# A change to a kernel

A Trainium2 kernel in raw Bass. Each change is traced through the code before it is run; then its result is given, and at the end why.

## The inputs

From the reference program:

~~~python
D_MODEL = 1024
BATCH = 1
SEQ = 128
DEPTH = 2
DEC_BATCH = 1
DEC_SEQ = 512
PAST_LEN = 128
GRID_W = 64
HEAD_DIM = 64
N_HEADS_A = 8
N_KV_HEADS = 2
Q_PER_KV = N_HEADS_A // N_KV_HEADS
N_HEADS_R = 8
D_ATTN = N_HEADS_A * HEAD_DIM
D_KV = N_KV_HEADS * HEAD_DIM
D_RWKV = N_HEADS_R * HEAD_DIM
WINDOW = 128
BLOCK = 128
ROPE_BASE = 10000.0
DECAY_RANK = 64
ICLR_RANK = 64
GATE_RANK = 128
CONV_W = 3
DECAY_SCALE = 0.606531
GN_EPS = 64e-5
N_KEYS = 128
N_EXPERTS = N_KEYS * N_KEYS
PEER_HEADS = 8
PEER_TOPK = 16
D_QUERY = 256
HALF_Q = D_QUERY // 2
PEER_CHUNK = 128
N_MOD = 6
EPS = 1e-6
NEG_INF = -1e30
D_IN = D_ATTN + 2 * D_KV + 3 * D_RWKV + 2 * DECAY_RANK + 2 * ICLR_RANK + GATE_RANK
kernel_name = "hybrid_dit_swa_rwkv7_peer_step"
~~~

## The kernel

This version passes the check below. Parts that the changes do not touch are left out, as marked.

~~~python
from contextlib import ExitStack, contextmanager
import numpy as np
import concourse.bass as bass
from concourse import mybir
F32 = mybir.dt.float32
F32R = mybir.dt.float32r
BF16 = mybir.dt.bfloat16
U32 = mybir.dt.uint32
ALU = mybir.AluOpType
ACT = mybir.ActivationFunctionType
AX = mybir.AxisListType
P = 128
D = 1024
KB = D // P
CTX, LAT = 128, 512
T = CTX + LAT
TILES = T // P
# ... lines 18 to 20 left out
HEADS = 8
# ... lines 22 to 29 left out
TOPK = 16
# ... lines 31 to 38 left out
FIRST_SEM = 110
# ... lines 40 to 59 left out
    def __init__(self, eng, sem, base=0):
        self.eng, self.sem, self.base, self.n = eng, sem, base, 0
# ... lines 62 to 69 left out
def bcast(ap, axis, n):
    ap = ap.unsqueeze(axis)
    shape = list(ap.shape)
    shape[axis] = n
    return ap.broadcast_to(shape)
def load_constants(nc, s):
    with ExitStack() as mem:
        cond = mem.enter_context(nc.sbuf_tensor("cond", [P, KB, 2], F32))
        tanh_c = mem.enter_context(nc.sbuf_tensor("tanh_c", [P, KB, 2], F32))
        with stage(nc, "c_loaded", "c_tanh", "c_chain") as (block, loaded, tanhed, chain):
# ... lines 80 to 90 left out
            def _(dve):
# ... lines 92 to 94 left out
                link(nc.vector.tensor_scalar(tanh_c[:], tanh_c[:], 0.5, 0.5, ALU.mult, ALU.add))
                link(nc.vector.tensor_tensor(cond[:], cond[:], tanh_c[:], ALU.mult))
                link(nc.vector.tensor_copy(s.silu_parts[:, :, 0:2], cond[:]))
                nc.vector.tensor_tensor(s.silu_parts[:, :, 2:4], cond[:], s.silu_parts[:, :, 0:2].bitcast(F32),
                                        ALU.subtract)
def modulation(nc, s, layer):
    CH = 4
    N = 48 // CH
    W = CH * P
    U = 3
    with ExitStack() as mem:
# ... lines 106 to 110 left out
        ps_t = mem.enter_context(nc.psum_tensor("mod_ps_t", [P, 48 * 4], F32))
        with stage(nc, "mod_pv", *["mod_w%d" % u for u in range(U)], "mod_hi", "mod_split", "mod_done", "mod_rows", "mod_turned",
# ... lines 113 to 143 left out
            def _(pe):
# ... lines 145 to 155 left out
                def turn(n, u):
                    pe.wait_ge(rows_ready, n + U + 1)
                    for c in range(CH):
                        last = nc.tensor.matmul(ps_t[:, bass.ds(n * (4 * CH) + 4 * c, 4)],
# ... lines 160 to 171 left out
            def _(dve):
                link = Chain(dve, chain)
                dve.sem_inc(split, U)
                with dve.Fori(0, N // U) as i:
                    for u in range(U):
                        dve.wait_ge(hi_ready, i * U + u + 1)
                        nc.vector.tensor_tensor(w_lo[:, u], w[:, u], w_hi[:, u].bitcast(F32),
                                                ALU.subtract).then_inc(split, 1)
                dve.wait_ge(pv_loaded, 16)
                dve.wait_ge(turned, N + U)
                parts = ps_t[:].rearrange("p (b h c) -> p b h c", h=2, c=2)
                link(nc.vector.tensor_tensor(s.mod[:], parts[:, :, 1, :], bcast(s.pvs("b_mod"), 2, 2), ALU.add))
                link(nc.vector.tensor_tensor(s.mod[:], s.mod[:], parts[:, :, 0, :], ALU.add))
                for gain, norm, scale in ((s.gain1, "norm1", KB), (s.gain2, "norm2", 4 * KB)):
                    link(nc.vector.tensor_scalar(gain[:], s.mod[:, scale:scale + KB, :], 1.0, None, ALU.add))
                    link(nc.vector.tensor_tensor(gain[:], gain[:], bcast(s.pvs(norm), 2, 2), ALU.mult))
def rms_modulate(nc, s, name, gain, shift, hi, lo):
    with ExitStack() as mem:
# ... lines 190 to 193 left out
        with stage(nc, name + "_sq_ready", name + "_summed", name + "_ms", name + "_root", name + "_h_ready",
# ... lines 195 to 216 left out
            def _(dve):
                link = Chain(dve, chain)
                dve.wait_ge(summed, KB)
                nc.vector.tensor_scalar(r[:].rearrange("p (q n) -> p q n", q=2), ps[:, :, 0:HALF],
                                        1.0 / D, EPS, ALU.mult, ALU.add).then_inc(ms_ready, 1)
# ... lines 222 to 224 left out
                def low_part(kb):
                    dve.wait_ge(hi_ready, kb + 1)
                    split.append(link.mark(nc.vector.tensor_tensor(lo[:, kb], h[:, kb % 3], hi[:, kb].bitcast(F32),
                                                                   ALU.subtract)))
                for kb in range(KB):
# ... lines 230 to 232 left out
                    for c, a, b in SEGMENTS:
                        last = nc.vector.tensor_scalar(h[:, kb % 3, a:b], h[:, kb % 3, a:b], gain[:, kb, c:c + 1],
                                                       s.mod[:, shift + kb, c:c + 1], ALU.mult, ALU.add)
# ... lines 236 to 246 left out
def project(nc, s, name, layer, first_block, n_blocks, unroll, hi, lo, evacuate, scores=None):
    U = unroll
    with ExitStack() as mem:
# ... lines 250 to 254 left out
        with stage(nc, *[name + "_loaded%d" % u for u in range(U)], name + "_hi_ready", name + "_split",
# ... lines 256 to 284 left out
            def _(dve):
# ... lines 286 to 288 left out
                def low_parts(i):
                    for u in range(U):
                        dve.wait_ge(hi_ready, i * U + u + 1)
                        nc.vector.tensor_tensor(w_lo[:, u], raw[:, u], w_hi[:, u].bitcast(F32),
                                                ALU.subtract).then_inc(split, 1)
# ... lines 294 to 322 left out
def head_norm(nc, s, name, blocks, n_blocks, piece, mean_scale, eps, finish):
# ... lines 324 to 327 left out
    with ExitStack() as mem:
        sq = mem.enter_context(nc.sbuf_tensor(name + "_sq", [P, cols], F32))
        ps = mem.enter_context(nc.psum_tensor(name + "_ps", [P, pieces, 512], F32))
        with stage(nc, name + "_sq_ready", name + "_summed", name + "_ms", name + "_root", name + "_chain") as \
# ... lines 332 to 351 left out
            def _(dve):
                link = Chain(dve, chain)
                for g in range(G):
                    dve.wait_ge(summed, g + 1)
                    nc.vector.tensor_scalar(part(sq, g).rearrange("p (n c) -> p n c", n=GP),
                                            ps[:, g * GP:(g + 1) * GP, 0:piece], mean_scale, eps, ALU.mult,
                                            ALU.add).then_inc(ms_ready, 1)
# ... lines 359 to 368 left out
def attention(nc, s, layer):
# ... lines 370 to 374 left out
    with ExitStack() as mem:
        def sb(name, shape):
            return mem.enter_context(nc.sbuf_tensor("at_" + name, shape, F32))
# ... lines 378 to 384 left out
        with mem.enter_context(ExitStack()) as inner:
            ps = inner.enter_context(nc.psum_tensor("rope_ps", [P, 5, LAT], F32))
            ps_v = inner.enter_context(nc.psum_tensor("rope_psv", [P, 2, 4 * P], F32))
            with stage(nc, "rope_loaded", "rope_kv_out", "rope_rotated", "rope_v_ready", "rope_cos",
# ... lines 389 to 410 left out
                def _(pool):
                    pool.wait_ge(loaded, 64)
                    pool.wait_ge(rotated, 1)
                    nc.gpsimd.tensor_tensor(s.z[:, 3:5, CTX:T], s.z[:, 3:5, CTX:T], bcast(rope[:, 0], 1, 2),
# ... lines 415 to 423 left out
                def _(dve):
# ... lines 425 to 431 left out
                    link(nc.vector.tensor_tensor(rot[:], ps[:], bcast(rope[:, 1], 1, 5), ALU.mult))
                    link(nc.vector.tensor_tensor(s.z[:, 0:3, CTX:T], s.z[:, 0:3, CTX:T], bcast(rope[:, 0], 1, 3),
                                                 ALU.mult))
                    dve.wait_ge(cos_done, 1)
                    link(nc.vector.tensor_tensor(s.z[:, 0:5, CTX:T], s.z[:, 0:5, CTX:T], rot[:], ALU.add))
# ... lines 437 to 444 left out
        top = sb("top", [P, HEADS])
# ... lines 446 to 448 left out
        ps_t = mem.enter_context(nc.psum_tensor("at_ps_t", [P, 2, 4 * P], F32))
        ps_o = mem.enter_context(nc.psum_tensor("at_ps_o", [P, 4, P], F32))
        head_halves = (slice(0, 4), slice(4, 8))
        with nc.Fori(0, TILES) as m:
            with stage(nc, "at_mask", "at_staged", "at_scores", "at_masked", "at_top", "at_exp",
# ... lines 454 to 468 left out
                def _(pe):
# ... lines 470 to 479 left out
                    for h in range(HEADS):
# ... lines 481 to 483 left out
                        for k in range(4):
                            last = nc.tensor.transpose(ps_t[:, h % 2, k * P:(k + 1) * P],
# ... lines 486 to 491 left out
                def _(dve):
# ... lines 493 to 497 left out
                    for n, hs in enumerate(head_halves):
                        for h in range(hs.start, hs.stop):
                            dve.wait_ge(scores, h + 1)
                            nc.vector.tensor_tensor_reduce(sm[:, h, :], ps_s[:, h % 2, :], mask[:], 1.0,
                                                           s.pvs("sink")[:, h:h + 1], ALU.add, ALU.max,
# ... lines 503 to 505 left out
                        nc.vector.tensor_tensor(sink_e[:, hs], s.pvs("sink")[:, hs], top[:, hs],
                                                ALU.add).then_inc(top_ready, 1)
                    for n, hs in enumerate(head_halves):
                        dve.wait_ge(exped, (n + 1) * (HEADS // 2 + 1))
                        link(nc.vector.tensor_tensor(den[:, hs], den[:, hs], sink_e[:, hs], ALU.add))
# ... lines 511 to 517 left out
                def _(act):
# ... lines 519 to 524 left out
                    for h in range(HEADS):
# ... lines 526 to 528 left out
                        nc.scalar.activation(pt[:, h % 2, :], ps_t[:, h % 2, :], ACT.Copy).then_inc(pt_taken, 1)
def rwkv_prepare(nc, s, layer, kmod1, cum):
# ... lines 531 to 533 left out
    with stage(nc, "conv_chain", "conv_x_out") as (block, chain, x_out):
# ... lines 535 to 539 left out
        def _(dve):
            with dve.Fori(0, 4) as i:
# ... lines 542 to 548 left out
                for src, dst, tap in blocks:
                    for _, a, e in SEGMENTS:
                        last = nc.vector.scalar_tensor_tensor(dst[:, :, a + 1:e], src[:, :, a:e - 1], tap[0],
                                                              dst[:, :, a + 1:e], ALU.mult, ALU.add)
                link(last)
                for src, dst, tap in blocks:
                    for _, a, e in SEGMENTS:
                        last = nc.vector.scalar_tensor_tensor(dst[:, :, a:e - 1], src[:, :, a + 1:e], tap[2],
                                                              dst[:, :, a:e - 1], ALU.mult, ALU.add)
                link(last)
    with ExitStack() as mem:
        ps = mem.enter_context(nc.psum_tensor("bonus_ps", [P, 8, 512], F32))
        with stage(nc, "bonus_ready", "bonus_summed", "bonus_chain") as (block, ready, summed, chain):
            @block.vector
            def _(dve):
                link = Chain(dve, chain)
                link(nc.vector.tensor_tensor(y, rkv[:, 0:4, :], rkv[:, 4:8, :], ALU.mult))
                nc.vector.tensor_tensor(y, y, bcast(s.pvs("r_k"), 2, T), ALU.mult).then_inc(ready, 1)
                nc.vector.tensor_tensor(kk, rkv[:, 4:8, :], bcast(s.pvs("k_k"), 2, T), ALU.mult)
# ... lines 568 to 577 left out
    with ExitStack() as mem:
# ... lines 579 to 583 left out
        with stage(nc, "rate_loaded", "rate_done", "rate_tanh", "rate_small", "rate_chain", "rate_wd", "rate_running",
# ... lines 585 to 641 left out
            def _(dve):
# ... lines 643 to 645 left out
                link(nc.vector.tensor_scalar(one_ka[:], s.pvs("k_a"), -1.0, 1.0, ALU.mult, ALU.add))
                for d in range(2):
                    a = kka[:, 4 * d:4 * d + 4, :]
                    dve.wait_ge(tanhed, 4 * d + 4)
                    link(nc.vector.tensor_scalar(a, a, 0.5, 0.5, ALU.mult, ALU.add))
                    for b in range(4):
                        last = nc.vector.tensor_scalar(kmod[d][:, b, :], a[:, b, :], s.pvs("k_a")[:, b:b + 1],
                                                       one_ka[:, b:b + 1], ALU.mult, ALU.add)
# ... lines 654 to 659 left out
                for d in range(2):
# ... lines 661 to 663 left out
                    link(nc.vector.tensor_scalar(c, c, 0.5, 0.5, ALU.mult, ALU.add))
                    for n in range(4 * d, 4 * d + 4):
                        flat = cum[:, n].rearrange("p c t -> p (c t)")
                        flat = flat if d == 0 else flat[:, ::-1]
                        last = nc.vector.tensor_tensor_scan(flat, running[:].rearrange("p c t -> p (c t)"), flat, 0.0,
                                                            ALU.mult, ALU.add)
class Stream:
    pass
def rwkv_stream(nc, s, w, d):
# ... lines 673 to 688 left out
    st.M, st.MT, st.X, st.a_tok, st.q1 = (blocks(home[n]) for n in ("M", "MT", "X", "a_tok", "q1"))
    st.nb, st.kt = blocks(home["nb"]), blocks(home["kt"])
    st.za, st.zq = st.PT0, st.PT1
    st.rr = channels(home["X"])
# ... lines 693 to 700 left out
    st.mask = lambda k: bcast(mask(k), 1, HEADS)
    st.mask4 = lambda k: bcast(bcast(mask(k), 1, RB), 1, 2)
    st.ident = bcast(w.ident2[:], 1, HEADS)
# ... lines 704 to 706 left out
def rwkv_scan(nc, s, w, layer):
# ... lines 708 to 713 left out
    with stage(nc, *["r%d_%s" % (d, n) for d in range(2) for n in names]) as (block, *sems):
# ... lines 715 to 730 left out
        def _(act):
# ... lines 732 to 749 left out
            def take_x(st, i, lv):
                act.wait_ge(st.e["x_done"], 5 * i + lv)
                nc.scalar.activation(st.X, st.ps[:, 0, :].rearrange("p (j v) -> p j v", v=CHUNK),
# ... lines 753 to 813 left out
        def _(dve):
# ... lines 815 to 829 left out
            def update(st, i, lv):
                e = st.e
                if lv < LEVELS - 1:
                    dve.wait_ge(e["mx_done"], 4 * i + lv)
                    dve.wait_ge(e["m_ready"], 5 * i + lv)
                    v.tensor_tensor(st.M, st.M, st.ps[:, 2, :].rearrange("p (j t) -> p j t", t=CHUNK),
                                    ALU.subtract).then_inc(e["m_ready"], 1)
                dve.wait_ge(e["mtx_done"], 5 * i + lv)
                dve.wait_ge(e["mt_ready"], 6 * i + lv)
                v.tensor_tensor(st.MT, st.MT, st.ps[:, 3, :].rearrange("p (j t) -> p j t", t=CHUNK),
                                ALU.subtract).then_inc(e["mt_ready"], 1)
# ... lines 841 to 846 left out
            for i in range(TILES):
# ... lines 848 to 855 left out
                for st in streams:
                    dve.wait_ge(st.e["prod_taken"], 5 * i + 3)
                    v.tensor_tensor(st.M, st.M, st.ident, ALU.add).then_inc(st.e["m_ready"], 1)
# ... lines 859 to 861 left out
                for st, at in zip(streams, marks):
                    dve.wait_ge(st.e["chain"], at)
                    v.tensor_tensor(st.MT, st.MT, st.ident, ALU.add).then_inc(st.e["mt_ready"], 1)
# ... lines 865 to 876 left out
                for st in streams:
                    dve.wait_ge(st.e["r_done"], i + 1)
                    v.tensor_tensor(st.rr.rearrange("p b (c t) -> p c b t", c=2),
                                    st.ps[:, 1:3, 0:256].rearrange("p c (b t) -> p c b t", b=RB),
                                    st.rT.rearrange("p b (c t) -> p c b t", c=2), ALU.add).then_inc(st.e["r_taken"], 1)
                for st in streams:
# ... lines 883 to 888 left out
                    v.tensor_tensor(y_of(st, i), st.ps[:, 1:3, 0:256].rearrange("p c (b t) -> p c b t", b=RB),
                                    y_of(st, i), ALU.add).then_inc(st.e["y0_taken"], 1)
                for n in range(2):
                    marks = []
                    for st, link in zip(streams, links):
# ... lines 894 to 902 left out
                        marks.append(link.mark(v.tensor_tensor(st.sum, st.ps[:, 3 * c, 0:256], now, ALU.add)))
                    for at, st, link in zip(marks, streams, links):
# ... lines 905 to 908 left out
                        v.tensor_tensor(st.state[1 - n], st.ps[:, 1, 0:256], st.sum, ALU.add).then_inc(st.e["chain"], 1)
                        link.n += 1
                    for st, link in zip(streams, links):
# ... lines 912 to 916 left out
                        else:
                            v.tensor_tensor(new, new, bcast(st.WC[:, i % 2, c], 2, CHUNK),
                                            ALU.mult).then_inc(st.e["st_ready"], 1)
                for st in streams:
# ... lines 921 to 923 left out
                    v.tensor_tensor(y_of(st, i), st.ps[:, 2, :].rearrange("p (c b t) -> p c b t", c=2, b=RB),
                                    y_of(st, i), ALU.add).then_inc(st.e["ys_taken"], 1)
        @block.tensor
        def _(pe):
# ... lines 928 to 958 left out
            for i in range(TILES):
# ... lines 960 to 991 left out
                for lv in range(1, LEVELS):
# ... lines 993 to 999 left out
                    for st in streams:
# ... lines 1001 to 1005 left out
                        if lv < LEVELS - 1:
                            chunk_product(st, 2, st.MT, st.X).then_inc(e["mx_done"], 1)
                        chunk_product(st, 3, st.X, st.MT).then_inc(e["mtx_done"], 1)
# ... lines 1009 to 1054 left out
def rwkv(nc, s, layer):
    with ExitStack() as mem:
        def sb(name, *shape):
            return mem.enter_context(nc.sbuf_tensor("rw_" + name, [P, *shape], F32))
# ... lines 1059 to 1062 left out
        with ExitStack() as work:
            def wb(name, *shape):
                return work.enter_context(nc.sbuf_tensor("rw_" + name, [P, *shape], F32))
# ... lines 1066 to 1072 left out
            for d in range(2):
# ... lines 1074 to 1081 left out
                for name in ("LT", "PT0", "PT1", "M", "MT", "X", "a_tok", "q1"):
# ... lines 1083 to 1094 left out
def rwkv_finish(nc, s, layer):
# ... lines 1096 to 1098 left out
    with ExitStack() as mem:
        ps = mem.enter_context(nc.psum_tensor("mean_ps", [P, 8, 512], F32))
        s.bonus_back, s.x_back = (nc.alloc_semaphore(n, num=FIRST_SEM - 2 + k) for k, n in enumerate(("bonus_back", "x_back")))
        with stage(nc, "mean_done") as (block, done):
# ... lines 1103 to 1112 left out
            def _(dve):
                dve.wait_ge(done, 1)
                yq = y.rearrange("p b (q n) -> p (b q) n", q=2)
                nc.vector.scalar_tensor_tensor(yq, ps[:, :, 0:HALF], -1.0 / HD, yq, ALU.mult, ALU.add)
    def affine(dve, link):
        for b in range(RB):
            last = nc.vector.tensor_scalar(y[:, b, :], y[:, b, :], s.pvs("ln_g")[:, b:b + 1],
                                           s.pvs("ln_b")[:, b:b + 1], ALU.mult, ALU.add)
        link(last)
        dve.wait_ge(s.bonus_back, 16)
        link(nc.vector.tensor_tensor(y, y, bonus, ALU.add))
    head_norm(nc, s, "gn", y.rearrange("p b t -> p (b t)"), 4, HALF, 1.0 / HD, GN_EPS, affine)
    with ExitStack() as mem:
        g2 = mem.enter_context(nc.sbuf_tensor("gate_w", [P, D_R], F32))
        ps = mem.enter_context(nc.psum_tensor("gate_ps", [P, 8, 512], F32))
        with stage(nc, "gate_loaded", "gate_tanh", "gate_ready", "gate_done") as (block, loaded, tanhed, ready, done):
# ... lines 1129 to 1144 left out
            def _(dve):
                dve.wait_ge(tanhed, 1)
                nc.vector.tensor_scalar(gd, gd, 0.5, 0.5, ALU.mult, ALU.add).then_inc(ready, 1)
# ... lines 1148 to 1154 left out
def split_mix(nc, s, hi, lo):
    with stage(nc, "mix_hi") as (block, hi_ready):
# ... lines 1157 to 1161 left out
        def _(dve):
            for b in range(KB):
                dve.wait_ge(hi_ready, b + 1)
                nc.vector.tensor_tensor(lo[:, b], s.mix[:, b], hi[:, b].bitcast(F32), ALU.subtract)
# ... lines 1166 to 1171 left out
def add_gated(nc, s, name, y, gate):
    with stage(nc, name + "_chain") as (block, chain):
        @block.vector
        def _(dve):
            for b in range(KB):
                for c, lo, hi in SEGMENTS:
                    nc.vector.scalar_tensor_tensor(s.x[:, b, lo:hi], y[:, b, lo:hi], s.mod[:, gate + b, c:c + 1],
                                                   s.x[:, b, lo:hi], ALU.mult, ALU.add)
def query_scores(nc, s, layer, hi, lo, best, best_f):
    with ExitStack() as mem:
# ... lines 1182 to 1188 left out
        s.x_away = nc.alloc_semaphore("x_away", num=FIRST_SEM - 2)
        with stage(nc, "keys_loaded") as (block, loaded):
            @block.sync
            def _(sp):
                sp.dma_start(s.d["x_spill"], s.x[:]).then_inc(s.x_away, 16)
# ... lines 1194 to 1205 left out
                last.then_inc(sc_done, 1)
        def take(dve, i, sc_done, sc_taken, chain):
            v, counted = nc.vector, Chain(dve, chain, i * 8)
            def link(ins=None):
                if ins is not None:
                    counted(ins)
                v.memset(idle[:], 0.0)
            for u in range(2):
                dve.wait_ge(sc_done, i * 2 + 2 + u + 1)
                v.tensor_copy(sc[:], ps[:, u, 0:TILES, :]).then_inc(sc_taken, 1)
                dve.wait_ge(sc_taken, i * 2 + 2 + u + 1)
                link()
                for m in range(TILES):
                    last = v.max(val[:, m, 0:8], sc[:, m, :])
                link(last)
                for m in range(TILES):
                    v.max_index(idx[:, m, 0:8], val[:, m, 0:8], sc[:, m, :])
                    last = v.match_replace(sc[:, m, :], val[:, m, 0:8], sc[:, m, :], MIN_F32)
                link(last)
                for m in range(TILES):
                    last = v.max(val[:, m, 8:16], sc[:, m, :])
                link(last)
                for m in range(TILES):
                    last = v.max_index(idx[:, m, 8:16], val[:, m, 8:16], sc[:, m, :])
                link(last)
                row = bass.ds(i * 2 + u, 1)
                v.tensor_copy(best[:, :, row, :].rearrange("p m a k -> p m (a k)"), val[:])
                v.tensor_copy(best_f[:, :, row, :].rearrange("p m a k -> p m (a k)"), idx[:])
        project(nc, s, "qry", layer, IN_BLOCKS + OUT_BLOCKS, Q_BLOCKS, 2, hi, lo, evacuate,
                (multiply, take))
def experts_first(nc, s, layer, hi, lo, best, best_f):
    H, K = HEADS, TOPK
    B, S, N = 4, 2, 16
    LEAD, ROWS = 6, 3
    CHUNKS = P // N
    TURN = ROWS * CHUNKS
    PIECE = 16
    with ExitStack() as mem:
        def sb(name, shape, dt=F32):
# ... lines 1245 to 1265 stand in the diff
        names = ["u_in0", "u_in1", "u_in2", "u_in3", "u_hi", "u_split", "a_done", "gelu", "a_out0", "a_out1", "iota_in",
                 "chain", "exp_in", "exped", "chosen", "turned", "copied", "hot", "oni", "onj", "grid_ps", "taken",
                 "stored0", "stored1"]
        with stage(nc, *["ef_" + n for n in names]) as (block, *sems):
            e = dict(zip(names, sems))
            u_in, a_out, stored = [e["u_in%d" % k] for k in range(4)], (e["a_out0"], e["a_out1"]), (e["stored0"], e["stored1"])
            @block.sync
            def _(sp):
                def load(r):
                    if r < N_KEYS:
                        if r >= 4:
                            sp.wait_ge(e["u_split"], r - 3)
                        sp.dma_start(u_raw[:, r % 4], s.d["expert_u"][bass.ds(layer * N_KEYS + r, 1)]
                                     .rearrange("a p k n -> p (a k) n")).then_inc(u_in[r % 4], 16)
                def store(r):
                    sp.wait_ge(e["gelu"], r + 1)
                    sp.dma_start(s.d["act_spill"][r], act_e[:, r % 2]).then_inc(a_out[r % 2], 16)
                def put(m, half, i):
                    sp.wait_ge(e["taken"], S + m * (P // B) + (half + 1) * (P // B // 2))
# ... lines 1285 to 1290 stand in the diff
                    load(r + 4)
                    store(r)
                for m in range(TILES):
                    for c in range(CHUNKS):
                        for j in range(ROWS):
                            r = LEAD + m * TURN + c * ROWS + j
                            load(r + 4)
                            if j < 2 and c >= 4:
                                put(m, 0, 2 * (c - 4) + j)
                            if j < 2 and c < 4 and m:
                                put(m - 1, 1, 2 * c + j)
                            store(r)
                for i in range(P // PIECE):
                    put(TILES - 1, 1, i)
                for r in range(LEAD + TILES * TURN, N_KEYS):
                    store(r)
                for k in range(2):
                    sp.wait_ge(a_out[k], 16 * N_KEYS // 2)
                    sp.wait_ge(stored[k], 16 * TILES * P // PIECE + 1)
            def tokens_of(c, n, u):
                return one_hot[:, c, n, :, u * B:(u + 1) * B].rearrange("p k t -> p t k")
            @block.tensor
            def _(pe):
                def row(m, at, blocks):
                    k = at % 2
                    if blocks[0] == 0:
                        pe.wait_ge(e["u_split"], m * TURN + at + 1)
                        if at >= 2:
                            pe.wait_ge(e["gelu"], m * TURN + at - 1)
                    for kb in blocks:
                        last = matmul_split(nc, ps_a[:, k], u_hi[:, k, kb], u_lo[:, k, kb], hi[:, kb], lo[:, kb],
                                            kb == 0, kb == KB - 1)
                    if blocks[-1] == KB - 1:
                        last.then_inc(e["a_done"], 1)
                def group(m, n):
                    u = n % S
                    pe.wait_ge(e["oni"], m * (P // B) + (n + 1 + B))
# ... lines 1328 to 1335 stand in the diff
                    for n in range(3):
                        last = nc.tensor.transpose(ps_t[:, n, :], ghk[:, n, :], s.ident[:])
                    last.then_inc(e["turned"], 1)
                def tile(m, more):
                    for c in range(CHUNKS):
                        at, n = LEAD + c * ROWS, c * B
                        if c == CHUNKS - 1 and more:
                            turn(m + 1)
                        row(m, at, range(0, 6))
                        group(m, n)
                        row(m, at, range(6, 8))
                        row(m, at + 1, range(0, 4))
                        group(m, n + 1)
                        row(m, at + 1, range(4, 8))
                        row(m, at + 2, range(0, 2))
                        group(m, n + 2)
                        row(m, at + 2, range(2, 8))
                        group(m, n + 3)
                pe.sem_inc(e["grid_ps"], S)
                for at in range(LEAD):
                    row(0, at, range(KB))
                turn(0)
                with pe.Fori(0, TILES - 1) as m:
                    tile(m, True)
                tile(TILES - 1, False)
                for at in range(LEAD + TILES * TURN, N_KEYS):
                    row(0, at, range(KB))
            @block.scalar
            def _(act):
                def high(m, at):
                    act.wait_ge(u_in[at % 4], m * (TURN // 4 * 16) + (at // 4 + 1) * 16)
                    if at >= 2:
                        act.wait_ge(e["a_done"], m * TURN + at - 1)
                    nc.scalar.activation(u_hi[:, at % 2], u_raw[:, at % 4], ACT.Copy).then_inc(e["u_hi"], 1)
                def gelu(m, at):
                    k = at % 2
                    act.wait_ge(e["a_done"], m * TURN + at + 1)
                    if at >= 2:
                        act.wait_ge(a_out[k], m * (TURN // 2 * 16) + at // 2 * 16)
                    nc.scalar.activation(act_e[:, k].rearrange("p (q n) -> p q n", q=2), ps_a[:, k, :, 0:HALF],
                                         ACT.Gelu_apprx_tanh).then_inc(e["gelu"], 1)
                def weights(m):
                    act.wait_ge(e["exp_in"], m + 1)
                    nc.scalar.activation(ghk[:, 2, :], ghk[:, 2, :], ACT.Exp).then_inc(e["exped"], 1)
                def widen(m, n):
                    act.wait_ge(e["hot"], m * CHUNKS + (n // B + 1))
                    act.wait_ge(e["grid_ps"], m * (P // B) + (n + 1))
                    nc.scalar.activation(on_j[:, n % S], tokens_of(n // B % 2, 1, n % B), ACT.Copy).then_inc(e["onj"], 1)
                def take(m, n):
                    half, at = n // (P // B // 2), n % (P // B // 2)
                    act.wait_ge(e["grid_ps"], m * (P // B) + (n + 1 + S))
                    if at == 0:
                        act.wait_ge(stored[half], m * (P // PIECE * 16) + 1)
                    nc.scalar.activation(grid[:, half, :, at * B:(at + 1) * B].rearrange("p i t -> p t i"),
                                         ps_g[:, n % S], ACT.Copy).then_inc(e["taken"], 1)
                def tile(m, more):
                    for c in range(CHUNKS):
                        at, n = LEAD + c * ROWS, c * B
                        widen(m, n + 1)
                        if c == 5 and more:
                            weights(m + 1)
                        take(m, n)
                        widen(m, n + 2)
                        gelu(m, at)
                        high(m, at + 2)
                        take(m, n + 1)
                        widen(m, n + 3)
                        gelu(m, at + 1)
                        high(m, at + 3)
                        take(m, n + 2)
                        if c < CHUNKS - 1 or more:
                            widen(m, n + 4)
                        gelu(m, at + 2)
                        high(m, at + 4)
                        take(m, n + 3)
                act.sem_inc(e["taken"], S)
                act.sem_inc(e["onj"], B)
                for half in range(2):
                    act.sem_inc(stored[half], 1)
                high(0, 0)
                high(0, 1)
                for at in range(LEAD):
                    gelu(0, at)
                    high(0, at + 2)
                    if at == 1:
                        weights(0)
                widen(0, 0)
                with act.Fori(0, TILES - 1) as m:
                    tile(m, True)
                tile(TILES - 1, False)
                for at in range(LEAD + TILES * TURN, N_KEYS):
                    gelu(0, at)
            @block.gpsimd
            def _(pool):
                def low(m, at):
                    pool.wait_ge(e["u_hi"], m * TURN + at + 1)
                    nc.gpsimd.tensor_tensor(u_lo[:, at % 2], u_raw[:, at % 4], u_hi[:, at % 2].bitcast(F32),
                                            ALU.subtract).then_inc(e["u_split"], 1)
                def spread(m, n):
# ... lines 1435 to 1442 stand in the diff
                        spread(m, n + 1)
                        spread(m, n + 2)
                        low(m, at + 2)
                        spread(m, n + 3)
                        low(m, at + 3)
                        if c < CHUNKS - 1 or more:
                            spread(m, n + 4)
                        low(m, at + 4)
                pool.sem_inc(e["oni"], B)
                for at in range(LEAD + 2):
                    low(0, at)
                spread(0, 0)
                with pool.Fori(0, TILES - 1) as m:
                    tile(m, True)
                tile(TILES - 1, False)
# ... lines 1458 to 1464 stand in the diff
                        return ap[:, bass.ds(m, 1), :, :].rearrange("p m (h c) k -> p (m h) c k", c=2)
                    def settle(ins):
                        link(ins)
# ... lines 1468 to 1474 stand in the diff
                            last = v.max(top[:, h, 0:8], cand[:, h, :])
                        settle(last)
                        for h in heads:
                            v.max_index(top_i[:, h, 0:8], top[:, h, 0:8], cand[:, h, :])
                            last = v.match_replace(cand[:, h, :], top[:, h, 0:8], cand[:, h, :], MIN_F32)
                        settle(last)
                        for h in heads:
                            last = v.max(top[:, h, 8:16], cand[:, h, :])
                        settle(last)
                        for h in heads:
                            last = v.max_index(top_i[:, h, 8:16], top[:, h, 8:16], cand[:, h, :])
                        settle(last)
                    def ranks():
                        v.tensor_tensor(g, top[:], top[:, :, 0:1].broadcast_to([P, H, K]),
                                        ALU.subtract).then_inc(e["exp_in"], 1)
                        v.tensor_scalar(slot_i[:, 0], top_i[:], 4, None, ALU.logical_shift_right)
# ... lines 1491 to 1500 stand in the diff
                        link(v.reciprocal(den[:], den[:]))
                        v.tensor_tensor(g, g, bcast(den[:], 2, K), ALU.mult).then_inc(e["chosen"], 1)
                    def keep():
# ... lines 1504 to 1510 stand in the diff
                    dve.wait_ge(e["oni"], m * (P // B) + c * B)
                    dve.wait_ge(e["onj"], m * (P // B) + c * B)
                    for n in range(2):
                        last = v.tensor_tensor(one_hot[:, c % 2, n], iota_b[:],
                                               bcast(num_hk[:, n, c % CHUNKS * N:(c % CHUNKS + 1) * N], 1, P),
                                               ALU.is_equal)
                    last.then_inc(e["hot"], 1)
                def tile(m, more):
                    parts = sequence(m + 1, Chain(dve, e["chain"], (m + 1) * LINKS)) if more else None
                    for c in range(CHUNKS):
                        if c < CHUNKS - 1:
                            one_hots(m, c + 1)
                        elif more:
                            dve.wait_ge(e["hot"], m * CHUNKS + CHUNKS)
                        if more:
                            parts[c]()
                            if c == CHUNKS - 1:
# ... lines 1528 to 1534 stand in the diff
                    part()
                assert link.n == LINKS, link.n
                for n in range(2):
                    last = v.tensor_tensor(one_hot[:, 0, n], iota_b[:], bcast(num_hk[:, n, 0:N], 1, P), ALU.is_equal)
                last.then_inc(e["hot"], 1)
                with dve.Fori(0, TILES - 1) as m:
                    tile(m, True)
                tile(TILES - 1, False)
    nc.all_engine_barrier(sems_to_clear=range(FIRST_SEM - 2, FIRST_SEM - 1))
    nc.release_semaphore(s.x_away)
def experts_second(nc, s, layer):
    G = 4
    GROUPS = N_KEYS // G
    with ExitStack() as mem:
        def sb(name, shape, dt=F32):
            return mem.enter_context(nc.sbuf_tensor("ex_" + name, shape, dt))
        y = sb("y", [P, KB, T])
        v_raw, v_hi, v_lo = sb("v_raw", [P, G, D]), sb("v_hi", [P, 2 * G, D], F32R), sb("v_lo", [P, 2 * G, D], F32R)
        g, a = sb("g", [P, 2, 2 * TILES, G, P // 2]), sb("a", [P, 2, G, T])
        wa = sb("wa", [P, 2, T])
        wa_hi, wa_lo = sb("wa_hi", [P, 2 * G, T], F32R), sb("wa_lo", [P, 2 * G, T], F32R)
        ps = mem.enter_context(nc.psum_tensor("ex_ps_y", [P, 4, 2, 512], F32))
        names = ["x_in", "v_in0", "v_in1", "v_in2", "v_in3", "ag_in0", "ag_in1", "v_hi", "v_split", "wa", "wa_hi",
                 "wa_split", "y_done", "y_added"]
        with stage(nc, *["es_" + n for n in names]) as (block, *sems):
            e = dict(zip(names, sems))
            v_in, ag_in = [e["v_in%d" % k] for k in range(G)], (e["ag_in0"], e["ag_in1"])
            @block.sync
            def _(sp):
                def load_v(i, k):
                    if i:
                        sp.wait_ge(e["v_split"], G * (i - 1) + k + 1)
                    sp.dma_start(v_raw[:, k], s.d["expert_v"][bass.ds(layer * N_KEYS + i * G + k, 1)]
                                 .rearrange("a p n -> p (a n)")).then_inc(v_in[k], 16)
                def load_ag(i):
                    if i >= 2:
                        sp.wait_ge(e["wa"], G * (i - 1))
                    sp.dma_start(a[:, i % 2], s.d["act_spill"][G * i:G * i + G].rearrange("r p t -> p r t")).then_inc(ag_in[i % 2], 16)
                    sp.dma_start(g[:, i % 2].rearrange("p n r t -> p n (r t)"),
# ... lines 1574 to 1603 left out
            def _(pool):
                with pool.Fori(0, GROUPS // 2) as i:
                    for h in range(2):
                        for k in range(G):
                            pool.wait_ge(e["v_hi"], i * (2 * G) + (G * h + k + 1))
                            nc.gpsimd.tensor_tensor(v_lo[:, G * h + k], v_raw[:, k], v_hi[:, G * h + k].bitcast(F32),
                                                    ALU.subtract).then_inc(e["v_split"], 1)
            @block.vector
            def _(dve):
# ... lines 1613 to 1619 left out
                def low_wa(i, h, k):
                    dve.wait_ge(e["wa_hi"], i * G + k + 1)
                    nc.vector.tensor_tensor(wa_lo[:, G * h + k], wa[:, k % 2], wa_hi[:, G * h + k].bitcast(F32),
                                            ALU.subtract).then_inc(e["wa_split"], 1)
                def add_y(i, b):
                    dve.wait_ge(e["y_done"], i * KB + (2 * KB + b + 1))
                    yb = y[:, b].rearrange("p (q n) -> p q n", q=2)
                    nc.vector.tensor_tensor(yb, yb, ps[:, b % 4, :, 0:HALF], ALU.add).then_inc(e["y_added"], 1)
# ... lines 1628 to 1649 left out
                for b in range(KB):
                    for c, at, z in SEGMENTS:
                        nc.vector.scalar_tensor_tensor(s.x[:, b, at:z], y[:, b, at:z], s.mod[:, 5 * KB + b, c:c + 1],
                                                       s.x[:, b, at:z], ALU.mult, ALU.add)
# ... lines 1654 to 1667 left out
def build(nc, d):
    with ExitStack() as mem:
        def sb(name, *shape):
            return mem.enter_context(nc.sbuf_tensor(name, [P, *shape], F32))
# ... lines 1672 to 1680 left out
        with nc.Fori(0, LAYERS) as layer:
            modulation(nc, s, layer)
            with ExitStack() as mixers:
                s.z = mixers.enter_context(nc.sbuf_tensor("z", [P, IN_BLOCKS, T], F32))
                with nc.sbuf_tensor("h1_hi", [P, KB, T], F32R) as hi, nc.sbuf_tensor("h1_lo", [P, KB, T], F32R) as lo:
# ... lines 1686 to 1690 left out
                with nc.sbuf_tensor("m_hi", [P, KB, T], F32R) as hi, nc.sbuf_tensor("m_lo", [P, KB, T], F32R) as lo:
                    split_mix(nc, s, hi, lo)
                    output_projection(nc, s, layer, hi, lo)
            with nc.sbuf_tensor("h2_hi", [P, KB, T], F32R) as hi, nc.sbuf_tensor("h2_lo", [P, KB, T], F32R) as lo:
                rms_modulate(nc, s, "n2", s.gain2, 3 * KB, hi, lo)
                shape = [P, TILES, 2 * HEADS, TOPK]
                with nc.sbuf_tensor("best", shape, F32) as best, nc.sbuf_tensor("best_f", shape, BF16) as best_f:
                    query_scores(nc, s, layer, hi, lo, best, best_f)
                    experts_first(nc, s, layer, hi, lo, best, best_f)
# ... lines 1700 to 1736 left out
        before = (a < b) if d == 0 else (a > b)
# ... lines 1738 to 1748 left out
def layout(x):
# ... lines 1750 to 1758 left out
    w_out = x["w_out"][:, np.r_[pairs, 512:D], :]
# ... lines 1760 to 1779 left out
    o["expert_v"] = x["expert_v"].reshape(-1, P, D)
# ... lines 1781 to 1788 left out
def kernel(**inputs):
# ... lines 1790 to 1803 left out
    tok = r["out_x_out"].transpose(2, 1, 0).reshape(T, D)
# ... lines 1805 to 1809 left out
~~~

## The check

Each version is built for the chip and then run in the instruction-level simulator with its race detector on. The run must end, and the outputs must be finite and agree with the reference within bounds. A version can fail by a data race, a semaphore race, a deadlock, NaN or inf, wrong values, a read of memory that it has not written, or a refusal by the build. The simulator fills memory that was never written with NaN and refuses most reads of bytes that still belong to an earlier tile.

## Change 1, to the kernel above

~~~diff
--- before.py
+++ after.py
@@ -1245,21 +1245,19 @@
             return mem.enter_context(nc.sbuf_tensor("tk_" + name, shape, dt))
         iota = sb("iota", [P, P])
         iota_b = sb("iota_b", [P, P, N], BF16)
-        hot = sb("hot", [P, 2, H, K, K], BF16)
+        hot = sb("hot", [P, H, K, K], BF16)
         top, top_i = sb("top", [P, H, K]), sb("top_i", [P, H, K], U32)
         slot_i, slot = sb("slot_i", [P, 2, H, K], U32), sb("slot", [P, 2, H, K], BF16)
-        ghk = sb("ghk", [P, 3, H * K])
         den, idle = sb("den", [P, H]), sb("idle", [P, 1])
-        num_hk, g_hk = sb("num_hk", [P, 2, P], BF16), sb("g_hk", [P, TILES * P])
+        num_hk, g_hk = sb("num_hk", [P, 2, P], BF16), sb("g_hk", [P, 2, TILES * P], F32R)
         one_hot = sb("one_hot", [P, 2, 2, P, N], BF16)
         grid = sb("grid", [P, 2, P, P // 2])
-        u_raw = sb("u_raw", [P, 4, KB, P])
         u_hi, u_lo = sb("u_hi", [P, 2, KB, P], F32R), sb("u_lo", [P, 2, KB, P], F32R)
         act_e = sb("act_e", [P, 2, T])
         room = s.x[:].rearrange("p b t -> p (b t)")
-        cand = room[:, 0:H * K * K].rearrange("p (h a) -> p h a", h=H)
-        on_j = room[:, 2048:3072].rearrange("p (u t n) -> p u t n", u=S, t=B)
-        on_i = room[:, 3072:4096].rearrange("p (u t n) -> p u t n", u=S, t=B)
+        ghk = room[:, 4 * D:4 * D + 3 * H * K].rearrange("p (c n) -> p c n", c=3)
+        u_raw = room[:, 0:4 * D].rearrange("p (r k n) -> p r k n", r=4, k=KB)
+        cand, on_j, on_i = sb("cand", [P, H, K * K]), sb("on_j", [P, S, B, P], F32R), sb("on_i", [P, S, 2, B, P], F32R)
         ps_a = mem.enter_context(nc.psum_tensor("ex_ps_a", [P, 2, 2, 512], F32))
         ps_g = mem.enter_context(nc.psum_tensor("tk_ps_g", [P, S, B, P], F32))
         ps_t = mem.enter_context(nc.psum_tensor("tk_ps_t", [P, 3, P], F32))
@@ -1285,6 +1283,7 @@
                     sp.dma_start(s.d["grid"][2 * m + half, :, i * PIECE:(i + 1) * PIECE],
                                  grid[:, half, i * PIECE:(i + 1) * PIECE]).then_inc(stored[half], 16)
                 sp.dma_start(iota[:], s.d["iota"]).then_inc(e["iota_in"], 16)
+                sp.wait_ge(s.x_away, 16)
                 for r in range(4):
                     load(r)
                 for r in range(LEAD):
@@ -1328,8 +1327,9 @@
                     pe.wait_ge(e["onj"], m * (P // B) + (n + 1 + B))
                     pe.wait_ge(e["taken"], m * (P // B) + (n + 1))
                     for t in range(B):
-                        last = nc.tensor.matmul(ps_g[:, u, t, :], on_j[:, u, t, :], on_i[:, u, t, :],
-                                                start=True, stop=True)
+                        for q in range(2):
+                            last = nc.tensor.matmul(ps_g[:, u, t, :], on_j[:, u, t, :], on_i[:, u, q, t, :],
+                                                    start=(q == 0), stop=(q == 1))
                     last.then_inc(e["grid_ps"], 1)
                 def turn(m):
                     pe.wait_ge(e["chosen"], m + 1)
@@ -1435,8 +1435,10 @@
                     pool.wait_ge(e["hot"], m * CHUNKS + (n // B + 1))
                     pool.wait_ge(e["grid_ps"], m * (P // B) + (n + 1))
                     at = bass.ds(m * P + n * B, B) if not isinstance(m, int) else slice(m * P + n * B, m * P + n * B + B)
-                    nc.gpsimd.tensor_tensor(on_i[:, n % S], tokens_of(n // B % 2, 0, n % B), bcast(g_hk[:, at], 2, P),
-                                            ALU.mult).then_inc(e["oni"], 1)
+                    for q in range(2):
+                        last = nc.gpsimd.tensor_tensor(on_i[:, n % S, q], tokens_of(n // B % 2, 0, n % B),
+                                                       bcast(g_hk[:, q, at].bitcast(F32), 2, P), ALU.mult)
+                    last.then_inc(e["oni"], 1)
                 def tile(m, more):
                     for c in range(CHUNKS):
                         at, n = LEAD + c * ROWS, c * B
@@ -1458,7 +1460,7 @@
             @block.vector
             def _(dve):
                 v = nc.vector
-                LINKS = 28
+                LINKS = 29
                 def sequence(m, link):
                     g = ghk[:, 2, :].rearrange("p (h k) -> p h k", k=K)
                     def row(ap):
@@ -1468,7 +1470,7 @@
                         v.memset(idle[:], 0.0)
                     def candidates():
                         pair = row(best)
-                        settle(v.tensor_tensor(cand.rearrange("p h (a b) -> p h a b", a=K),
+                        settle(v.tensor_tensor(cand[:].rearrange("p h (a b) -> p h a b", a=K),
                                              bcast(pair[:, :, 0, :], 3, K), bcast(pair[:, :, 1, :], 2, K), ALU.add))
                     def top16(heads):
                         for h in heads:
@@ -1491,10 +1493,10 @@
                         link(v.tensor_scalar(slot_i[:, 1], top_i[:], K - 1, None, ALU.bitwise_and))
                         link(v.tensor_copy(slot[:], slot_i[:]))
                     def numbers(c):
-                        link(v.tensor_tensor(hot[:, c], bcast(slot[:, c], 3, K),
+                        link(v.tensor_tensor(hot[:], bcast(slot[:, c], 3, K),
                                              bcast(bcast(iota_b[:, 0:K, 0], 1, K), 1, H), ALU.is_equal))
-                        link(v.tensor_tensor(hot[:, c], hot[:, c], bcast(row(best_f)[:, :, c, :], 2, K), ALU.mult))
-                        link(v.tensor_reduce(ghk[:, c, :].rearrange("p (h k) -> p h k", k=K), hot[:, c], AX.X, ALU.add))
+                        link(v.tensor_tensor(hot[:], hot[:], bcast(row(best_f)[:, :, c, :], 2, K), ALU.mult))
+                        link(v.tensor_reduce(ghk[:, c, :].rearrange("p (h k) -> p h k", k=K), hot[:], AX.X, ALU.add))
                     def normalise():
                         dve.wait_ge(e["exped"], m + 1)
                         link(v.tensor_reduce(den[:], g, AX.X, ALU.add))
@@ -1504,7 +1506,8 @@
                         dve.wait_ge(e["turned"], m + 1)
                         v.tensor_copy(num_hk[:], ps_t[:, 0:2])
                         at = slice(0, P) if isinstance(m, int) else bass.ds(m * P, P)
-                        link(v.tensor_copy(g_hk[:, at], ps_t[:, 2]))
+                        link(v.tensor_copy(g_hk[:, 0, at], ps_t[:, 2]))
+                        link(v.tensor_tensor(g_hk[:, 1, at], ps_t[:, 2], g_hk[:, 0, at].bitcast(F32), ALU.subtract))
                     return [lambda: (candidates(), top16((0, 1))), lambda: top16((2, 3)), lambda: top16((4, 5)),
                             lambda: (top16((6, 7)), ranks()), lambda: numbers(0), lambda: numbers(1), normalise, keep]
                 def one_hots(m, c):
@@ -1528,7 +1531,6 @@
                                 one_hots(m, c + 1)
                 dve.wait_ge(e["iota_in"], 16)
                 v.tensor_copy(iota_b[:], bcast(iota[:], 2, N)).then_inc(e["copied"], 1)
-                dve.wait_ge(s.x_away, 16)
                 dve.wait_ge(e["copied"], 1)
                 link = Chain(dve, e["chain"])
                 for part in sequence(0, link):
~~~

### Trace

1. The hunks, in order.
- Buffers: `hot` loses its leading 2. `g_hk` becomes [P, 2, 640] F32R. `cand`, `on_j` and `on_i` become own tensors, the last two F32R, with a q axis on `on_i`. `ghk` and `u_raw` become views of `s.x`.
- SP: `sp.wait_ge(s.x_away, 16)` is added after the iota DMA.
- PE: two matmuls per token, over q.
- Pool: two multiplies per group, with one increment of `oni`.
- DVE: `LINKS` goes 28 to 29; `cand[:]`; `hot[:]` is used for both c; `keep` writes two halves of `g_hk`; `dve.wait_ge(s.x_away, 16)` is removed.

2. Extents in `s.x`. `room` holds 8 * 640 = 5120 words. `u_raw` takes 0 to 4095 and `ghk` takes 4096 to 4479. Both are inside and disjoint. Each `u_raw[:, r % 4]` is still [P, 8, 128], so the DMA shapes stand.

3. Space. Changes per partition: `hot` -4096, `ghk` -1536, `u_raw` -16384, `g_hk` 5120 - 2560 = +2560, `cand` +8192, `on_j` +4096, `on_i` +8192. The net is +1024 bytes. The tk tensors now sum to about 140836; `hi`, `lo` add 40960, `s.x` 20480, `best` and `best_f` 7680, making 209956. Against about 208 KiB usable, about 3000 remain for `s.mod`, gains, `silu_parts`, the identity and the parameter vectors, among others. Their declarations are left out, so the total cannot be completed; the ones whose sizes the printed uses show (384 + 128 + 128 + 512) leave about 1884. No refusal is shown.

4. PE accumulation. Does `start=(q == 0)` for token t+1 harm token t? `ps_g[:, u]` is 4 * 128 words, one 2 KiB bank. The Trainium skill's PSUM page says the first flag clears written-bits across the bank but leaves data. The order is t outer and q inner, so t=0 finishes both q before t=1 clears. The q=1 matmul finds its own bits just set and adds. Both operands are F32R, written by ACT and Pool with that output dtype. The sum is onehot*(high + low), which is the weight with a smaller rounding error than one F32R factor.

5. Pool and `on_i`. At n=0 the wait is `grid_ps >= 1`, met by the seed S=2. At n=2 it is 3, so group 0 is complete before slot 0 is rewritten; at m=1, n=0 it is 33, so 31 groups are done, group 30 (slot 0) included. PE waits `oni >= n + 5` with seed 4, thus n+1 groups. The unsignalled q=0 multiply precedes q=1 on each Pool core, and completion of q=1 needs all cores, each past its share of q=0. The two write different q slices and neither reads the other. The group count per tile stays 32, so DVE's `oni` waits hold.

6. `LINKS`. candidates 1, top16 four times 4 = 16, ranks 2, numbers 3 + 3, normalise 2, keep 2: 29. The assertion holds, and later tiles base their chain at (m+1) * 29.

7. `keep`. `link(v.tensor_copy(g_hk[:, 0, at], ps_t[:, 2]))` comes before the subtract that reads half 0. The subtract has one PSUM and one SBUF input. Chain's `__call__` body is left out; `settle` and the other read-after-write pairs use it as the completion wait. Pool reaches `g_hk` only after `e["hot"]`, incremented later on DVE than the linked subtract. Columns differ per m, so earlier readers are untouched.

8. `hot` single. `numbers(0)` ends in a linked reduce that reads `hot`; `numbers(1)` overwrites it after that link. Ordered.

9. `u_raw` against the spill. `sp.dma_start(s.d["x_spill"], s.x[:]).then_inc(s.x_away, 16)` reads all 5120 words. `load(0)` now follows SP's new wait, so DMA writes to words 0 to 4095 are ordered after it. Reuse at r=4 waits `u_split >= 1`, and `low(0,0)` itself waits `u_hi`, so both readers of slot 0 are done.

10. `ghk` against the spill. Who orders DVE's writes to words 4096 to 4479? In `sequence(0)`, the first is in `ranks()`: `v.tensor_tensor(g, top[:], ...)`, covering words 4352 to 4479; then `numbers(0)` writes 4096 onward. DVE's waits before that are `iota_in` 16, `copied` 1, and its own chain. The `x_away` wait that once stood there is gone.

11. Could another wait carry that order? SP issues the iota DMA before its own `x_away` wait, so `iota_in` proves nothing about the spill. Both go through SP's queue, but the skill's DMA page states that completion is not FIFO per issuing engine. `normalise` waits `exped`, and ACT issues `weights(0)` only after `gelu(0, 1)`, which needs `u_in` and hence `x_away`; that closes `normalise` and later tiles. But `ranks` and both `numbers` run earlier, since `exp_in` is what ranks itself produces. The `stage` helper's body and the inner waits of query_scores are left out; no printed line there waits `x_away`, and the surviving wait on SP suggests the stages do not drain it.

12. Remaining places. ACT's Exp writes `ghk[:, 2]` after `exp_in` and after `u_in`, so it is ordered after the spill. PE's `turn` waits `chosen`. No cycle arises: SP's wait needs only the spill DMA, and `ranks` needs no expert row. The clear of `x_away` follows the stage and a barrier. In experts_second, the reload of `s.x` lies after this stage, whose last reads of `u_raw` feed `u_split` and finally the stores that SP awaits.

13. Weighing. Arithmetic, counts, banks and slots hold. The open accesses are DVE's writes of `ghk` in `ranks()`, `numbers(0)` and `numbers(1)` at m=0, into bytes that the spill DMA reads, with no printed wait between. In time the spill probably ends long before, during the query projection, so values should be right; a detector that goes by ordering should report it. The doubt left is whether an unseen line or queue order covers it. Forecast: a data race on `s.x`.

Verdict before the run: it fails with a data race (chance of passing: 30 in 100).

### Result

The version passed the check. It also gave the right result on a Trainium2 chip.

## Why change 1 passed

A near version was refused by the build:

~~~text
AssertionError: ran out of SBUF while allocating tensor tk_act_e (dt.float32[128, 2, 640]); need 5120B, have 3648B (base=225696, top=229344)
  line 1806, in kernel: build(nc, dram)
  line 1703, in build: experts_first(nc, s, layer, hi, lo, best, best_f)
  line 1258, in experts_first: act_e = sb("act_e", [P, 2, T])
  line 1245, in sb: return mem.enter_context(nc.sbuf_tensor("tk_" + name, shape, dt))
~~~

From that version to this one (the hunks that bear on the fault; one other is left out):

~~~diff
--- before.py
+++ after.py
@@ -1246,19 +1246,17 @@
         iota = sb("iota", [P, P])
         iota_b = sb("iota_b", [P, P, N], BF16)
-        hot = sb("hot", [P, 2, H, K, K], BF16)
+        hot = sb("hot", [P, H, K, K], BF16)
         top, top_i = sb("top", [P, H, K]), sb("top_i", [P, H, K], U32)
         slot_i, slot = sb("slot_i", [P, 2, H, K], U32), sb("slot", [P, 2, H, K], BF16)
-        ghk = sb("ghk", [P, 3, H * K])
         den, idle = sb("den", [P, H]), sb("idle", [P, 1])
         num_hk, g_hk = sb("num_hk", [P, 2, P], BF16), sb("g_hk", [P, 2, TILES * P], F32R)
         one_hot = sb("one_hot", [P, 2, 2, P, N], BF16)
         grid = sb("grid", [P, 2, P, P // 2])
-        u_raw = sb("u_raw", [P, 4, KB, P])
         u_hi, u_lo = sb("u_hi", [P, 2, KB, P], F32R), sb("u_lo", [P, 2, KB, P], F32R)
         act_e = sb("act_e", [P, 2, T])
         room = s.x[:].rearrange("p b t -> p (b t)")
-        cand = room[:, 0:H * K * K].rearrange("p (h a) -> p h a", h=H)
-        on_j = room[:, 2048:3072].rearrange("p (u t n) -> p u t n", u=S, t=B).bitcast(F32R)
-        on_i = room[:, 3072:5120].rearrange("p (u q t n) -> p u q t n", u=S, q=2, t=B).bitcast(F32R)
+        ghk = room[:, 4 * D:4 * D + 3 * H * K].rearrange("p (c n) -> p c n", c=3)
+        u_raw = room[:, 0:4 * D].rearrange("p (r k n) -> p r k n", r=4, k=KB)
+        cand, on_j, on_i = sb("cand", [P, H, K * K]), sb("on_j", [P, S, B, P], F32R), sb("on_i", [P, S, 2, B, P], F32R)
         ps_a = mem.enter_context(nc.psum_tensor("ex_ps_a", [P, 2, 2, 512], F32))
         ps_g = mem.enter_context(nc.psum_tensor("tk_ps_g", [P, S, B, P], F32))
@@ -1286,4 +1284,5 @@
                                  grid[:, half, i * PIECE:(i + 1) * PIECE]).then_inc(stored[half], 16)
                 sp.dma_start(iota[:], s.d["iota"]).then_inc(e["iota_in"], 16)
+                sp.wait_ge(s.x_away, 16)
                 for r in range(4):
                     load(r)
@@ -1495,8 +1494,8 @@
                         link(v.tensor_copy(slot[:], slot_i[:]))
                     def numbers(c):
-                        link(v.tensor_tensor(hot[:, c], bcast(slot[:, c], 3, K),
+                        link(v.tensor_tensor(hot[:], bcast(slot[:, c], 3, K),
                                              bcast(bcast(iota_b[:, 0:K, 0], 1, K), 1, H), ALU.is_equal))
-                        link(v.tensor_tensor(hot[:, c], hot[:, c], bcast(row(best_f)[:, :, c, :], 2, K), ALU.mult))
-                        link(v.tensor_reduce(ghk[:, c, :].rearrange("p (h k) -> p h k", k=K), hot[:, c], AX.X, ALU.add))
+                        link(v.tensor_tensor(hot[:], hot[:], bcast(row(best_f)[:, :, c, :], 2, K), ALU.mult))
+                        link(v.tensor_reduce(ghk[:, c, :].rearrange("p (h k) -> p h k", k=K), hot[:], AX.X, ALU.add))
                     def normalise():
                         dve.wait_ge(e["exped"], m + 1)
@@ -1533,5 +1532,4 @@
                 dve.wait_ge(e["iota_in"], 16)
                 v.tensor_copy(iota_b[:], bcast(iota[:], 2, N)).then_inc(e["copied"], 1)
-                dve.wait_ge(s.x_away, 16)
                 dve.wait_ge(e["copied"], 1)
                 link = Chain(dve, e["chain"])
~~~

Two places were tight: space, and `s.x` while its spill is still being read.

Space: the near version stopped at `tk_act_e` with base 225696 and top 229344. It needed 5120 bytes and had 3648, so it was 1472 short. This version drops one copy of `hot` (4096), `ghk` (1536) and `u_raw` (16384) as separate tensors and adds `cand`, `on_j`, `on_i` (8192 + 4096 + 8192). That is 1536 less, ending at 229280 by the message's figures, 64 below the top. Halving `hot` and moving `ghk` into `s.x` are both needed. The message's limit is the deciding rule here. One `hot` is safe because `numbers(0)` ends in a linked reduce.

Spill: `sp.wait_ge(s.x_away, 16)` precedes the loads into `u_raw`. For `ghk`, `dve.wait_ge(e["iota_in"], 16)` likely carries the order. SP issues the iota DMA after the spill. The Trainium skill's DMA page says a later descriptor's completion on one engine's queue means the earlier one has finished reading, and that HWDGE uses the lowest-numbered k engines. If iota's 128 rows take all 16, its full count covers the spill. The DRAM shapes are not printed, and which edge the detector used is not shown.

The trace in hindsight. Step 11 went wrong: "SP issues the iota DMA before its own `x_away` wait, so `iota_in` proves nothing about the spill." Whether SP itself waited is not the question. DVE waits for iota's full count, and the hazard is a write after a read. The line cited, that completion is not FIFO per issuing engine, is explained on that page by a later k = 1 DMA after a k = 16 one. The same page grants that earlier reads on an engine's queue are finished. `iota[:]` has 128 partitions, so k = 16 could have been tested before the order was denied. Step 13 inherits the error. Step 10 lists DVE's waits correctly, and `iota_in` is among them.

Step 3's sums recount correctly, with a net growth of 1024, but its "about 1884" left omitted the unprinted tensors; the message implies 64. The steps on PSUM, Pool and `LINKS` hold.

To carry over. When a change drops a wait on a DMA that reads a buffer before an overwrite, check whether a later DMA on the same HWDGE queue, using all the same engines, is awaited in full: by the DMA page that covers the earlier reads.
